# Two-layer transformer with modulated norms, masked attention and gated convolution

A Trainium2 kernel in Tile, and a series of changes to it. Each change is traced through the code, then its result is given.

Operands are split into a high and a low F32R part, so that each product is a sum of matmuls into PSUM banks shared by the tags "pp", "mx", "st", "ov" and "tr". For each attention group, attn_prep loads QH and QL, finds score maxima from "mx" banks, and writes the negated maxima into the first rows of QL. attn_gen then forms each score block from `KA` with `QH` plus `KB` with `QL`, where ones in `KB[0:4, :]` apply the maxima, and ScalarE takes the exponential. Generators interleave this work with projections, norms and modulation, one step per yield. Dependencies between instructions, and slots counted by `bufs` for each tag, order the engines; intermediate Q, K and V pass through DRAM tiles.

## The inputs

The reference program's inputs, by name, type and shape:

~~~text
x: float32 [1, 1024, 1024]
c: float32 [1, 1024]
ctx: float32 [1, 256, 1024]
c_ctx: float32 [1024]
mod_w: float32 [2, 1024, 3072]
mod_b: float32 [2, 3072]
norm_g: float32 [2, 1024]
ev_w_in: float32 [1, 1024, 2560]
ev_w_out: float32 [1, 1024, 1024]
a_q_gain: float32 [1, 64]
a_k_gain: float32 [1, 64]
b_sink: float32 [1, 8]
od_w_in: float32 [1, 1024, 3584]
od_w_out: float32 [1, 1024, 1024]
c_dw_w: float32 [1, 31, 512]
c_dw_b: float32 [1, 512]
c_ln_g: float32 [1, 512]
c_ln_b: float32 [1, 512]
d_rpb: float32 [1, 8, 15, 31]
final_g: float32 [1024]
~~~

## The kernel

This version passes the check below. Parts that the changes do not touch are left out, as marked.

~~~python
import numpy as np
from contextlib import nullcontext, ExitStack, contextmanager
from itertools import chain
import concourse.bass as bass
import concourse.tile as tile
from concourse import mybir
from concourse._compat import with_exitstack
from concourse.masks import make_identity
F32 = mybir.dt.float32
F32R = mybir.dt.float32r
ALU = mybir.AluOpType
AF = mybir.ActivationFunctionType
AX = mybir.AxisListType
PSUM = bass.MemoryType.PSUM
DRAM = bass.MemoryType.DRAM
P = 128
DK = 8
NCTX = 256
NLAT = 1024
NTOK = NCTX + NLAT
EPS = 1e-6
SCALE = 0.125
NEG = -1.0e30
CHUNKS = ((0, 256), (256, 512), (768, 512))
NR, NW = 16, 40
NCOL = (0, 24)
QCOLS = (((0, 16), (0, 24), (8, 24), (16, 16), (24, 8)), ((0, 8), (0, 16), (0, 24), (8, 24), (16, 16)))
EDGE = (1, 3)
KROWS = ((0, 8), (0, 11), (4, 15), (8, 16))
BMO = (0, 320, 320, 760)
LOOK0, LOOK1 = 3, 3
LEAD = (3, 4)
AHEAD = 3
BSW, BMW = 768, 1080
CWB = 12
VSH = 5
VORD = (1, 2, 0)
WBN = 8
TRV = "pp"
HALF = {'half': 3, 'hf': 2}
STG = {"pair": 2, "vT": 1, "spo": 2}
OCE, ODE, OHE = ('v', 'g', 'g')
YB = 1
WPR = 3
VS0 = 12
N0 = 9
NLAST = (48, 28)
PFB = 2
MWB, WRB = 2, 4
OHQ = 0
PCB = 3
PSH = 4
MODP = ((), (1, 3, 6))
FL = (80, -98)
LAG = (0, 0, 6, 12)
WV = (73, 53, 77, 24, 12)
SQ = (0, 1)
EV0 = "e0 c0 f0".split()
EVS = "e1 c1 e2 c2 f1 f2".split()
NEV = 30
BCT = ("mx", "ov", "mx")
TRT = ("tr", "tr", "st")
def SQT(k, e):
    return ("ph", "pl")[k - 1]
OPEN = (6, 7)
BEHIND = {}
FNP = ((0, 2, 4, 6), (0, 2), (6,))
SQP = (2, 3, 4, 5, 6)
SQK = (7,)
SQG = (3, 5)
ENDS = ((0, 0, 512), (1, 0, 256), (1, 256, 256))
LATE = 100
EARLY = {2: lambda g, h, c: next(g[0].prep), 4: lambda g, h, c: h(0), 8: lambda g, h, c: c(),
         10: lambda g, h, c: next(g[1].prep), 14: lambda g, h, c: g[0].load_bs(), 18: lambda g, h, c: g[1].load_bs()}
NFILL = (34, 34, 34)
HV = (('gggvvvvg',) * 3, ('gggvvvvg', 'vvvgvvvg', 'gggvvvvg'))
O1 = (6, 84, 46, 14)
TICK0, TICK1 = (1, 3)
PLAN = 'pavaa0vabvnabbvabrbbwcVHcccw1Ch2nrh'
LASTN = (0, 2, 3)
MWR = "ABVx"
XA = 4
ORDER = (2, 3, 0, 1)
QORD = (2, 3, 4, 0, 5, 6, 1, 7, 8, 9)
class Group:
    def __init__(self, **k):
        self.__dict__.update(k)
@with_exitstack
def tile_kernel(ctx: ExitStack, tc: tile.TileContext, a, out):
    nc = tc.nc
    VE, SC, GP, PE, SY = nc.vector, nc.scalar, nc.gpsimd, nc.tensor, nc.sync
    cp = ctx.enter_context(tc.tile_pool(name="cp", bufs=1, reuse_waits="tile"))
    bigp = ctx.enter_context(tc.tile_pool(name="bigp", bufs=5))
    dp = ctx.enter_context(tc.tile_pool(name="dp", bufs=1, space=DRAM))
    ps = ctx.enter_context(tc.tile_pool(name="ps", bufs=2, space=PSUM))
    BUFS = {"pp": 2, "mx": 2, "st": 2, "ov": 1, "tr": 1}
# ... lines 97 to 101 left out
    def bank(tag, name):
        if tag == "pp" and solo[0] and not sums[0]:
            turn[0] += 1
            tag = ("pp", "mx")[turn[0] // 2 % 2]
        return ps.tile([P, 512], F32, tag=tag, name=name, bufs=BUFS[tag])
    uid = [0]
    def nm(s):
        uid[0] += 1
        return f"{s}_{uid[0]}"
    def dram(name, shape, dt=F32):
        return dp.tile(shape, dt, tag=name, name=name)
    def const(name, shape, eng=SY, pool=None):
        t = (pool or cp).tile(shape, F32, tag=name, name=name)
        eng.dma_start(t, a[name])
        return t
    cc = const("cc", [P, DK, 2])
    identr = cp.tile([P, P], F32R, tag="ident", name="ident")
    with tc.tile_pool(name="idp", bufs=1) as idp:
        eye = idp.tile([P, P], F32, tag="eye", name="eye")
# ... lines 121 to 123 left out
    ones = cp.tile([P, 2], F32, tag="ones", name="ones")
    VE.memset(ones, 1.0 / 1024.0)
    one = cp.tile([P, 2], F32, tag="one", name="one")
    VE.memset(one, 1.0)
    mhalf = cp.tile([P, 16], F32, tag="mhalf", name="mhalf")
    VE.memset(mhalf, -0.5)
    csil = cp.tile([P, DK, 2], F32, tag="csil", name="csil")
    cth = cp.tile([P, DK, 2], F32, tag="cth", name="cth")
# ... lines 132 to 134 left out
    modT = [cp.tile([P, 24, 2], F32, tag=f"modT{l}", name=f"modT{l}") for l in range(2)]
    gs = [cp.tile([P, DK, 2], F32, tag=f"gs{l}", name=f"gs{l}") for l in range(2)]
    mm0, xl, pmm = [], [], []
    @contextmanager
    def after_x():
        with tc.issue_after(xl[0].ins) if xl else ExitStack():
            yield
    def mw_tile():
        ring = MWR if mwp[0] is not None else "ABAV"
        mk[0] += 1
        t = ring[mk[0] % len(ring)]
        if t == "x":
            w = mwp[0].tile([P, 1024], F32, tag="mwx", name=nm("mw"), bufs=2)
        else:
            w = a0.tile([P, 1920 if t == "V" else NTOK], F32, tag={"A": "KA", "B": "KB", "V": "V"}[t], name=nm("mw"),
                        bufs=2)
        return w[:, 0:1024].rearrange("p (d n) -> p d n", d=2)
    @contextmanager
    def after_mod(k):
        with ExitStack() as cx:
            for m in mm0[-k:]:
                cx.enter_context(tc.issue_after(m.ins))
            yield
    def mod_half(pool, l, part, j):
# ... lines 159 to 167 left out
        row = a0.tile([P, 512], F32, tag="ost", name=nm("mrow"), bufs=2)[0:2, :]
# ... lines 169 to 182 left out
    def mod_half_v(pool, l, part, j, conds):
        c0 = part * 1024 + j * 512
        pool, tag, bufs = (kvp, "QH", 3) if mwp[0] is not None else (pool, "macc", 2)
        accs = [pool.tile([P, 512], F32, tag=tag, name=nm("macc"), bufs=bufs) for _ in conds]
        runs = accs
        if mwp[0] is None:
            made_v[0] += 1
            if made_v[0] <= PSH:
                runs = [ps.tile([P, 512], F32, tag="mx", name=nm("mrun"), bufs=BUFS["mx"]) for _ in conds]
        pre = []
        for dk in range(DK):
# ... lines 194 to 203 left out
            else:
                w = pool.tile([P, 512], F32, tag="mw", name=nm("mw"), bufs=MWB)
# ... lines 206 to 227 left out
    def rsqrt(pool, v, n, tag):
        r = pool.tile([P, 16], F32, tag=tag + "r", name=nm("nr"), bufs=2)
        steps[1] = GP.tensor_tensor(r[:, :n], v, mhalf[:, :n], op=ALU.pow)
        return r
    steps = [None] * 3
    def rstd_steps(pool, accs, n, tag, inv=1.0, tr="tr"):
# ... lines 234 to 242 left out
        v = pool.tile([P, 8], F32, tag="rbv", name=nm("rbv"), bufs=2)
# ... lines 244 to 253 left out
    def later(n):
        p = tc.cur_priority
        tc.cur_priority = p + n
        yield
        tc.cur_priority -= n
    def run(gen):
        while True:
            try:
                next(gen)
            except StopIteration as e:
                return e.value
    def new_h(c):
        if c == 0:
            t = bigp.tile([P, 2, DK, 256], F32R, tag="big", name=nm("hc"))
            return (t[:, 0], t[:, 1])
        th = bigp.tile([P, DK, 512], F32R, tag="big", name=nm("hh"))
        tl = bigp.tile([P, DK, 512], F32R, tag="big", name=nm("hl"))
        return (th, tl)
    def Hs(h, part, tok, n, dk):
        c = 0 if tok < 256 else (1 if tok < 768 else 2)
        o = tok - CHUNKS[c][0]
        return h[c][part][:, dk, o : o + n]
    def split(src, hi, lo, heng="s", leng="g"):
        if heng == "s":
            SC.copy(hi, src)
        else:
            VE.tensor_copy(hi, src)
        (GP if leng == "g" else VE).tensor_tensor(lo, src, hi.bitcast(F32), op=ALU.subtract)
# ... lines 282 to 294 left out
    def mm3(o, lh, ll, rh, rl, first, last):
        PE.matmul(o, lh, rh, start=first, stop=False)
        PE.matmul(o, lh, rl, start=False, stop=False)
        done[0] = PE.matmul(o, ll, rh, start=False, stop=last)
    raws = []
    def load_w(pool, src, c0, nco, width, bufs, leng=lambda dk: "g", dks=range(DK), rb=WPR):
        wh, wl = {}, {}
        for dk in dks:
            raw = pool.tile([P, width], F32, tag="wr", name=nm("wr"), bufs=rb)
            raws.append(SY.dma_start(raw[:, :nco], src[dk * P : (dk + 1) * P, c0 : c0 + nco]))
            h = pool.tile([P, width], F32R, tag="wh", name=nm("wh"), bufs=bufs)
            lo = pool.tile([P, width], F32R, tag="wl", name=nm("wl"), bufs=bufs)
            split(raw[:, :nco], h[:, :nco], lo[:, :nco], "s", leng(dk))
            wh[dk] = h
            wl[dk] = lo
        return wh, wl
    def silu2(psrc, dst):
        SC.activation(dst, psrc, AF.Tanh, scale=0.5)
        VE.scalar_tensor_tensor(dst, dst, 1.0, psrc, op0=ALU.add, op1=ALU.mult)
    kvp = ctx.enter_context(tc.tile_pool(name="kvp", bufs=1, reuse_waits="tile"))
    bd = const("k_bd", [12, 4], SC, kvp)
    Ks, Vs = [], []
    def v_tiles(pool, n, bufs=1):
        Vs[:] = [pool.tile([P, n, 192], F32R, tag="V", name=nm("Vt"), bufs=bufs) for _ in range(bufs)]
        for V in Vs:
            GP.memset(V[:, :, 128:192].bitcast(F32), 1.0)
    def k_tiles(pool, n, bufs=1):
        KA = pool.tile([P, n * P], F32R, tag="KA", name=nm("KAt"), bufs=bufs)
        KB = pool.tile([P, n * P], F32R, tag="KB", name=nm("KBt"), bufs=bufs)
        GP.memset(KB[0:64, :].bitcast(F32), 0.0)
        GP.memset(KB[0:4, :].bitcast(F32), 1.0)
        Ks.append((KA, KB))
    def load_k(k, ks):
        KA, KB = Ks[k % len(Ks)]
        SY.dma_start(KA.bitcast(F32), ks)
        return KA, KB
    QLs = []
    def next_ql():
        QLs.append(QLs.pop(0))
        return QLs[-1]
    def clear_ql():
        QLs[:] = [kvp.tile([P, 512], F32R, tag="QL", name=nm("QL"), bufs=3) for _ in range(3)]
        for q in QLs:
            GP.memset(q[0:64].bitcast(F32), 0.0)
    def attn_prep(pool, g):
        QH = pool.tile([P, 512], F32R, tag="QH", name=nm("QH"), bufs=3)
        QL = next_ql()
        g.QH, g.QL = QH, QL
        g.load_q(QH, QL)
        yield
        mp = pool.tile([P, 4, 4], F32, tag="mp", name=nm("mp"), bufs=2)
        if g.sink is not None:
            sk1, sk8 = g.sink
            SC.copy(mp[:, :, g.nmp], sk8)
        yield from g.maxes(QH, mp)
        nr = 12 if g.sink is not None else 4
        nmt = pool.tile([P, 12], F32R, tag="nmt", name=nm("nmt"), bufs=2)
        VE.tensor_reduce(nmt[:, 0:4], mp[:, :, 0 : g.nmp + (g.sink is not None)], axis=AX.X, op=ALU.max, negate=True)
        if g.sink is not None:
            se = pool.tile([P, 4], F32, tag="se", name=nm("se"), bufs=2)
            VE.scalar_tensor_tensor(se, nmt[:, 0:4].bitcast(F32), SCALE, sk1, op0=ALU.mult, op1=ALU.add)
            SC.activation(nmt[:, 4:8], se, AF.Exp)
            SC.activation(se, se, AF.Exp)
            VE.tensor_tensor(nmt[:, 8:12], se, nmt[:, 4:8].bitcast(F32), op=ALU.subtract)
        for _ in range(3):
            yield
        tr2 = bank("tr", nm("trn"))
        PE.transpose(tr2[0:nr, 0:P], nmt[:, 0:nr].bitcast(F32), ident)
        VE.tensor_tensor(QL[0:nr, :].rearrange("p (h q) -> p h q", h=4),
                         tr2[0:nr, None, 0:P].broadcast_to([nr, 4, P]),
                         bd[0:nr, :, None].broadcast_to([nr, 4, P]), op=ALU.mult)
    def cut(ap, q, n):
        if isinstance(q, tuple):
            return ap.rearrange("p (r c) -> p r c", c=32)[:, :, q[0] : q[0] + q[1]]
        return ap[:, q : q + n]
    def flat(ap, q, n):
        return ap[:, :n].rearrange("p (r c) -> p r c", c=q[1]) if isinstance(q, tuple) else ap[:, :n]
    def attn_gen(pool, groups, vshare, look, nexts=None):
# ... lines 373 to 376 left out
        def flush():
# ... lines 378 to 383 left out
            V = g.v(k)
# ... lines 385 to 389 left out
            if last:
                if g.sink is not None:
                    PE.matmul(g.ov, g.skm(), g.QL[0:12, :], start=False, stop=True)
                r1 = pool.tile([P, 8, 32], F32, tag="r1", name=nm("r1"), bufs=1)
                r8 = pool.tile([P, 8], F32, tag="r8", name=nm("r8"), bufs=2)
                rb = pool.tile([P, 256], F32, tag="rb", name=nm("rb"), bufs=1)
# ... lines 396 to 412 left out
        def prepare(x, n):
            while n and work and work[0][0] <= x:
                if next(work[0][1], work) is work:
                    work.pop(0)
                else:
                    n -= 1
# ... lines 419 to 424 left out
        for x, (g, t) in enumerate(items):
            if x + AHEAD < len(items):
                items[x + AHEAD][0].ahead(items[x + AHEAD][1])
            if t == 0:
# ... lines 429 to 431 left out
                for k in g.ids:
                    next(preps[k])
                    work.append((x + LEAD[layer[0]], preps[k]))
            rate = g.rate * max(len(work), 1)
            k, q0, n, extra = g.tiles[t]
            KA, KB = g.k()
            st = bank("st", nm("st"))
            cs = slice(k * P, (k + 1) * P)
            sf = flat(st, q0, n)
            sts.append(PE.matmul(sf, KA[:, cs], cut(g.QH, q0, n), start=True, stop=False))
            if not g.bias:
                for lhs, rhs in extra():
                    PE.matmul(st[:, :n], lhs, rhs, start=False, stop=False)
            PE.matmul(sf, KB[:, cs], cut(g.QL, q0, n), start=False, stop=True)
            ph = pool.tile([P, 512], F32R, tag="ph", name=nm("ph"), bufs=look + 1)
            pl = pool.tile([P, 512], F32R, tag="pl", name=nm("pl"), bufs=look + 1)
            pf = pool.tile([P, 512], F32, tag="pf" if layer[0] else "ost", name=nm("pf"), bufs=PFB)
            if g.bias and extra is not None:
                VE.tensor_tensor(flat(pf, q0, n), sf, extra(), op=ALU.add)
                SC.activation(pf[:, :n], pf[:, :n], AF.Exp)
            else:
                SC.activation(pf[:, :n], st[:, :n], AF.Exp, scale=1.0 if g.bias else SCALE)
            cnt[0] += 1
            split(pf[:, :n], ph[:, :n], pl[:, :n], "s", "v" if cnt[0] % vshare == 0 else "g")
# ... lines 456 to 466 left out
        while pend:
            flush()
            yield
    def weave(main, nmain, fill, nfill, last=True, all_fill=True, lag=0):
        done = 0
        for k in range(nmain):
# ... lines 473 to 486 left out
    Qd = [[dram(f"Q{u}_{j}", [P, 2, 2, P]) for j in range(10)] for u in range(4)]
    Kd = [dram(f"K{u}", [P, NTOK]) for u in range(4)]
    Vd = [dram(f"V{u}", [P, 10, P]) for u in range(4)]
    Gs = [dram(f"G{u}", [P, 2, NTOK]) for u in range(4)]
    X1 = dram("X1", [P, DK, NLAT])
    modb = cp.tile([P, 2, 24], F32, tag="modb", name="modb")
    normg = cp.tile([P, 2, DK], F32, tag="normg", name="normg")
# ... lines 494 to 497 left out
    a0 = a0x.enter_context(tc.tile_pool(name="a0", bufs=1, reuse_waits="tile"))
    sink = const("sink", [P, 8], SC, kvp)
    sink8 = kvp.tile([P, 8], F32, tag="sink8", name="sink8")
    VE.tensor_scalar(sink8, sink, 8.0, None, op0=ALU.mult)
    KAs, KBs, V0s = [None] * 4, [None] * 4, [None] * 4
    PIECES = {1: (0, 2), 5: (2, 6), 9: (6, 10)}
    both = []
    def kv_tiles(u):
        if not both:
            for _ in range(2):
                both.append((a0.tile([P, NTOK], F32R, tag="KB", name=nm("KBt"), bufs=2),
                             a0.tile([P, 10, 192], F32R, tag="V", name=nm("Vt"), bufs=2)))
                GP.memset(both[-1][0][0:64, :].bitcast(F32), 0.0)
                GP.memset(both[-1][0][0:4, :].bitcast(F32), 1.0)
                GP.memset(both[-1][1][:, :, 128:192].bitcast(F32), 1.0)
        KAs[u] = a0.tile([P, NTOK], F32R, tag="KA", name=nm("KAt"), bufs=2)
        KBs[u], V0s[u] = both[ORDER.index(u) % 2]
    def load_kv(u, j0, j1):
        ts = slice(j0 * P, j1 * P)
        SY.dma_start(KAs[u][:, ts].bitcast(F32), Kd[u][:, ts])
        SY.dma_start(V0s[u][:, j0:j1, 0:128].bitcast(F32), Vd[u][:, j0:j1])
    def copy_k(KA, KB):
        SC.copy(KB[64:128, :], KA[0:64, :].bitcast(F32))
    def group0(u, qb):
        isb = u >= 2
        def load_q(QH, QL):
            src = Qd[u][qb].rearrange("(e d) s a t -> d s e (a t)", e=2)
            for dst, s in ((QH[0:64, :], 0), (QH[64:128, :], 0), (QL[64:128, :], 1)):
                SY.dma_start(dst.bitcast(F32).rearrange("d (e c) -> d e c", e=2), src[:, s])
        def gate():
            gt = a0.tile([P, 2, P], F32, tag="gt", name=nm("gt"), bufs=2)
            SY.dma_start(gt, Gs[u][:, :, qb * P : (qb + 1) * P])
            g.gt = gt
        def maxes(QH, mp):
            KA, KB = KAs[u], KBs[u]
            if qb == QORD[0] and u != ORDER[0]:
                copy_k(KA, KB)
            def two(qs, n, keys):
                ms = [bank("mx", nm("mx")) for _ in range(2)]
                for j in range(len(keys[0])):
                    for s, K in enumerate((KA, KB)):
                        r = slice(s * 64, s * 64 + 64)
                        ks = keys[s][j]
                        h_ = qs[s][j]
                        PE.matmul(ms[s][:, j * n : (j + 1) * n], QH[r, h_ * P : (h_ + 1) * P], K[r, ks : ks + n],
                                  start=True, stop=True)
                return ms
            ms = two(((0, 1), (2, 3)), 256, ((0, 0), (0, 0)))
            for s, mx in enumerate(ms):
                VE.tensor_reduce(mp[:, 2 * s : 2 * s + 2, 0], mx.rearrange("p (i k) -> p i k", i=2),
                                 axis=AX.X, op=ALU.max)
            yield
            yield
            if qb < 2:
                return
            if not isb:
                for hd in range(4):
                    ms = two(((hd,), (hd,)), 512, ((256,), (768,)))
                    for k, mx in enumerate(ms):
                        VE.tensor_reduce(mp[:, hd, 1 + k : 2 + k], mx, axis=AX.X, op=ALU.max)
                    yield
                    yield
            else:
                lo, hi = max(qb - 1, 2), min(qb + 2, 10)
                n = (hi - lo) * P
                mo = (lo - (qb - 1)) * P
                for hd in (0, 2):
                    ms = two(((hd,), (hd + 1,)), n, ((lo * P,), (lo * P,)))
                    for k, mx in enumerate(ms):
                        VE.tensor_tensor_reduce(out=mx[:, :n], in0=mx[:, :n], in1=bmask[:, mo : mo + n],
                                                op0=ALU.add, op1=ALU.max, accum_out=mp[:, hd + k, 1:2],
                                                scale=1.0, scalar=-3.0e38)
                    yield
                    yield
        def last():
            pass
        def mask(m):
            return lambda: [(identr, bmt[:, m, None, :].broadcast_to([P, 4, P]))]
        def none():
            return []
        kt = [(0, none), (1, none)]
        if qb >= 2:
            if isb:
                if qb > 2:
                    kt.append((qb - 1, mask(0)))
                kt.append((qb, none))
                if qb < 9:
                    kt.append((qb + 1, mask(1)))
            else:
                kt += [(k, none) for k in range(2, 10)]
        def den(dn, e):
            return dn.rearrange("p (e f q) -> p f e q", f=2, e=2)[:, :, e, :]
        def finish(ov, rb):
            y = a0.tile([P, 2, P], F32, tag="y", name=nm("y"), bufs=YB)
            for e in range(2):
                es = slice(e * 64, (e + 1) * 64)
                VE.tensor_tensor(y[es], den(ov[0:64, :], e), rb[es, :].rearrange("p (a q) -> p a q", a=2),
                                 op=ALU.mult)
# ... lines 596 to 609 left out
    NSTEP = (168, 84)
    with ExitStack() as p0x:
        w0p = p0x.enter_context(tc.tile_pool(name="w0p", bufs=1, reuse_waits="tile"))
        W0B = 8
        def load_w0(src, u, n, dks=range(DK)):
            return load_w(w0p, a[src], u * n, n, 384, W0B, dks=dks, rb=WRB)
        with tc.tile_pool(name="st0", bufs=1, reuse_waits="tile") as st0:
# ... lines 617 to 619 left out
            def load_x(c):
                t0, n = CHUNKS[c]
                if c == 2:
                    tags = ["ph"] * 4 + ["pl"] * 4
                    xraw[c] = [a0.tile([P, n], F32, tag=t, name=nm("xr2"), bufs=LOOK0 + 1) for t in tags]
                else:
                    t = st0.tile([P, DK, n], F32, tag=f"xr{c}", name=f"xr{c}")
# ... lines 627 to 633 left out
            def norm_x(c):
                n = CHUNKS[c][1]
                acc = kvp.tile([P, 512], F32, tag="QH", name=nm("acc"), bufs=3)
                for dk in range(DK):
                    if dk == 0:
                        SC.activation(acc[:, :n], xraw[c][0], AF.Square)
                    else:
                        sq = kvp.tile([P, 512], F32, tag="QL", name=nm("sq"), bufs=3)
# ... lines 642 to 644 left out
            def norm_bc(c, acc, pool):
                n = CHUNKS[c][1]
                return run(rstd_steps(pool, [acc], n, "st"))[:, :n]
# ... lines 648 to 653 left out
            def h_part(dks):
                make_h(0, made[0], lambda dk, c=made[0]: xraw[c][dk], bcs[made[0]], h[made[0]], dks)
# ... lines 656 to 689 left out
        ap = p0x.enter_context(tc.tile_pool(name="p0", bufs=1, reuse_waits="tile"))
# ... lines 691 to 694 left out
        bmt = a0.tile([P, 2, P], F32R, tag="bmt", name="bmt")
        sk = a0.tile([12, P], F32R, tag="sk", name="sk")
        cst = a0.tile([P, 512], F32, tag="ost", name="cst", bufs=2)
# ... lines 698 to 706 left out
        def tick():
            beat[0] += 1
            if beat[0] % (TICK0 if solo[0] else TICK1) == 0:
                with later(LATE):
                    if mark[0] is None or solo[0]:
                        next(mods, None)
                    else:
                        with tc.issue_after(mark[0].ins):
                            next(mods, None)
        gw = {}
        def load_g0(u):
            wh, wl = {}, {}
            for d2 in range(4):
                h_ = a0.tile([P, 2, 256], F32R, tag="ph", name=nm("gh"), bufs=LOOK0 + 1)
                l_ = a0.tile([P, 2, 256], F32R, tag="pl", name=nm("gl"), bufs=LOOK0 + 1)
                raw = a0.tile([P, 2, 256], F32, tag="ost", name=nm("gr"), bufs=2)
# ... lines 723 to 729 left out
        def proj_gate(u, ms):
# ... lines 731 to 733 left out
            for m, c in ms:
# ... lines 735 to 743 left out
                sg = ap.tile([P, 640], F32, tag="rt2", name=nm("sg"), bufs=2)
# ... lines 745 to 749 left out
        def rope(pp, pc, jp, jj):
            j = 2 * jp - 2 + jj
            t2 = ap.tile([P, 640], F32, tag="rt2", name=nm("rt"), bufs=2)[:, 0:320].rearrange("p (h d) -> p h d", d=64)
# ... lines 753 to 762 left out
        def proj_qkv(u, w):
            wh, wl = w or load_w0("ev_qkv", u, 384)
            for jp in range(5):
# ... lines 766 to 769 left out
                pc = ap.tile([P, 2, 384], F32, tag="pc", name=nm("pc"), bufs=PCB)
# ... lines 771 to 790 left out
                if u < 2:
                    t2 = ap.tile([P, 2, 5, 64], F32, tag="rt2", name=nm("rt2"), bufs=2)
                    SC.activation(t2, p5, AF.Square)
                    ss = ap.tile([P, 16], F32, tag="ss", name=nm("ss"), bufs=2)
# ... lines 795 to 801 left out
                vs = ap.tile([P, 2, 2, 64], F32R, tag="vs", name=nm("vs"), bufs=2)
# ... lines 803 to 817 left out
        def qk_tail(u, j, pc):
# ... lines 819 to 821 left out
            qs = ap.tile([P, 2, 384], F32R, tag="qs", name=nm("qs"), bufs=2)
# ... lines 823 to 830 left out
        def mod_steps():
            for part in (2,):
                for j in range(2):
                    yield from mod_half_v(ap, 0, part, j, (0, 1))
            for part in range(3):
                for j in range(2):
                    yield from mod_half_v(ap, 1, part, j, (0, 1) if part < 2 else (0,))
        mods = mod_steps()
        def gblocks(k):
            if k:
                return [], [(m, c) for c in range(3) for m in range(2)]
            return [(0, c) for c in range(3)], [(1, c) for c in range(3)]
        def fill0(k, w=None):
            yield from proj_qkv(ORDER[k], w)
            while tails and k:
                qk_tail(*tails.pop(0))
                yield
            yield from proj_gate(ORDER[k], gblocks(k)[0])
        for _ in fill0(0, w0):
            pass
        solo[0] = sums[0] = False
        while hold[0]:
            next(mods)
        assert not tails
        clear_ql()
        kv_tiles(ORDER[0])
        for j in PIECES:
            load_kv(ORDER[0], *PIECES[j])
        SY.dma_start(KBs[ORDER[0]][64:128, :].bitcast(F32), Kd[ORDER[0]][0:64])
        main = attn_gen(a0, [group0(u, qb) for u in ORDER for qb in QORD], VS0, LOOK0)
        for k in range(3):
            u = ORDER[k]
            n = NSTEP[u // 2] + (12 if k == 0 else 0)
            n0 = 0 if k else N0
            if not k:
                weave(main, n0, proj_gate(u, gblocks(k)[1]), 9, False)
            weave(main, n - n0 - NLAST[u // 2], fill0(k + 1), NFILL[k], False)
            weave(main, NLAST[u // 2], proj_gate(ORDER[k + 1], gblocks(k + 1)[1]), 18, False)
        run(mods)
    dwb = const("dwb", [P, 4])
# ... lines 871 to 876 left out
    QD = [dram(f"QD{i}", [2, 192, 2, 512]) for i in range(4)]
    KD = [dram(f"KD{i}", [2, P, 12 * P]) for i in range(4)]
    VD = [dram(f"VD{i}", [P, 12, 2, P]) for i in range(4)]
    GD = [dram(f"GD{i}", [P, 2, 512]) for i in range(4)]
    O1d = dram("O1d", [P, 3, 2, 512])
    WB = WBN
    def pair(name, n=512, tag="pair"):
        return (stg[0] if tag == "spo" else lp).tile([P, 2, NR * NW], F32R, tag=tag, name=nm(name), bufs=STG[tag])[:, :, :n]
    def halves(ap):
        return ap.rearrange("p (r h q) -> p h r q", h=2, q=32)
    def half(name, tag="half"):
        return lp.tile([P, 512], F32, tag=tag, name=nm(name), bufs=HALF[tag])
    def proj1(wh, wl, m, c):
        t0, n = CHUNKS[c]
        pp = bank("pp", nm("p1"))
        es = slice(m * P, (m + 1) * P)
        for dk in range(DK):
            mm3(pp[:, :n], wh[dk][:, es], wl[dk][:, es], Hs(h1, 0, t0, n, dk), Hs(h1, 1, t0, n, dk),
                dk == 0, dk == DK - 1)
            if dk % 3 == 1:
                yield
        return pp
    bg = iter(())
    def pump(k):
        for _ in range(k):
            next(bg, None)
    stg = [None]
    def conv_glu(w, i, U, c):
        t0, n = CHUNKS[c]
        o = t0 - 256
        pv_ = yield from proj1(*w, 0, c)
        pg = yield from proj1(*w, 1, c)
        th = half("thc")
        SC.activation(th, pg, AF.Tanh, scale=0.5)
        VE.scalar_tensor_tensor(U[:, 15 + o : 15 + o + n], th, 1.0, pv_, op0=ALU.add, op1=ALU.mult)
    def conv_u(pool, bufs):
        U = pool.tile([P, NLAT + 30], F32, tag="U", name=nm("U"), bufs=bufs)
        GP.memset(U[:, 0:15], 0.0)
        GP.memset(U[:, NLAT + 15 : NLAT + 30], 0.0)
        return U
# ... lines 917 to 930 left out
    with tc.tile_pool(name="o0", bufs=1, reuse_waits="tile", side="right") as op_:
# ... lines 932 to 935 left out
        def load_oh(fs):
            f0, f1 = fs[0], fs[-1] + 1
            for c in range(3):
                t0, n = CHUNKS[c]
                if fs == parts[0]:
                    oh[c] = new_h(c)
                    x1.append(op_.tile([P, DK, n], F32, tag=f"x1_{c}", name=nm("x1"), bufs=1))
# ... lines 943 to 947 left out
        def load_x1(e2):
            for c in range(3):
                t0, n = CHUNKS[c]
                es = slice(2 * e2, 2 * e2 + 2)
                SC.dma_start(x1[c][:, es], a["cT"][:, es] if c == 0 else a["xT"][:, es, t0 - 256 : t0 - 256 + n])
        WO = 8
# ... lines 954 to 964 left out
        def out0_part(fs):
            for e2 in range(4):
                w = load_w(op_, a["ev_wo"], e2 * 256, 256, 256, WO, dks=fs, rb=2)
                if fs == parts[0]:
                    load_x1(e2)
                for e in (2 * e2, 2 * e2 + 1):
                    for c in range(3):
                        yield from out0(fs, e, c, *w)
        accs = {}
        def final_proj(c):
# ... lines 975 to 977 left out
            accs[c] = [pool.tile([P, 512], F32, tag=tag, name=nm("acc1"), bufs=bufs)[:, :n] for _ in range(na)]
            for e in range(DK):
# ... lines 980 to 985 left out
                else:
                    if c < 2:
                        sq = op_.tile([P, 512], F32, tag="sq1", name=nm("sq1"), bufs=1)
                    else:
                        sq = kvp.tile([P, 512], F32, tag="QL", name=nm("sq1"), bufs=3)
# ... lines 991 to 994 left out
        def norm_h(c, tag, tr):
            n = CHUNKS[c][1]
            bc = yield from rstd_steps(op_, accs[c], n, tag, tr=tr)
            h1[c] = new_h(c)
            make_h(1, c, lambda dk: x1[c][:, dk, :], bc[:, :n], h1[c])
            yield
        def go(gen, n):
            for _ in range(n):
                next(gen, None)
        def through_attention():
            yield from fp[1]
            next(nh[1])
            yield
            for _ in range(2):
                next(fp[0])
                yield
# ... lines 1011 to 1020 left out
        wp = ctx.enter_context(tc.tile_pool(name="wp", bufs=1, reuse_waits="tile"))
        lp = ctx.enter_context(tc.tile_pool(name="l1", bufs=1, reuse_waits="tile"))
        ux = ctx.enter_context(ExitStack())
        up = ux.enter_context(tc.tile_pool(name="u0", bufs=1, reuse_waits="tile"))
# ... lines 1025 to 1044 left out
    with ExitStack():
        def conv_steps(vp, i, U):
            ps2 = [bank("st", nm("cps")) for _ in range(2)]
            acc2 = vp.tile([P, NLAT], F32, tag="cacc2", name=nm("cacc2"), bufs=1)
            for k in range(31):
                u, w = U[:, k : k + NLAT], taps[:, i, k : k + 1]
                if k % 4 == 3:
                    t = acc2 if k == 3 else vp.tile([P, NLAT], F32, tag="ptmp", name=nm("ptmp"), bufs=1)
# ... lines 1053 to 1063 left out
            acc = vp.tile([P, NLAT], F32, tag="cacc", name=nm("cacc"), bufs=1)
# ... lines 1065 to 1069 left out
        def ln_steps(vp, c):
            cs = slice(c * 512, (c + 1) * 512)
            uc = vp.tile([P, 4, 512], F32, tag="uc", name=nm("uc"), bufs=2)
            SY.dma_start(uc, Uc[:, :, cs])
            gcs = [vp.tile([P, 512], F32, tag="gc", name=nm("gc"), bufs=4) for _ in range(4)]
            s1 = vp.tile([P, 512], F32, tag="s1", name=nm("s1"), bufs=2)
            s2 = vp.tile([P, 512], F32, tag="s2", name=nm("s2"), bufs=1)
# ... lines 1077 to 1088 left out
            for i in range(4):
# ... lines 1090 to 1092 left out
                else:
                    sq = vp.tile([P, 512], F32, tag="sql", name=nm("sql"), bufs=2)
# ... lines 1095 to 1101 left out
            for i in range(4):
                gc = gcs[i]
                VE.scalar_tensor_tensor(uc[:, i], uc[:, i], lng[:, i : i + 1], s2, op0=ALU.mult, op1=ALU.mult)
                th = vp.tile([P, 512], F32, tag="sql", name=nm("thl"), bufs=2)
# ... lines 1106 to 1112 left out
        def by_col(ap, c):
            return ap.rearrange("p (t r j) -> p r t j", t=5, j=8)[:, (c - 1) * 8 : c * 8]
        def window(ap, h_):
            w = ap.rearrange("p (r c) -> p r c", c=64)[:, :, NCOL[h_] : NCOL[h_] + NW]
            return w.rearrange("p r (t j) -> p r t j", j=8)
        def d_proj(i):
# ... lines 1119 to 1134 left out
            for c in (1, 2, 0):
# ... lines 1136 to 1144 left out
                if c == 1:
                    sk2 = stg[0].tile([P, 2, 2 * NR * NW], F32R, tag="spk", name=nm("spk"), bufs=1)
# ... lines 1147 to 1194 left out
        with tc.tile_pool(name="cv", bufs=1, reuse_waits="tile") as vp:
# ... lines 1196 to 1198 left out
            def convs():
                for i in range(4):
                    while not full or len(Us) <= i:
                        yield
                    yield from conv_steps(vp, i, Us[i])
            bg = convs()
            for i in range(4):
                U = conv_u(vp, 3) if i else Us[0]
# ... lines 1207 to 1214 left out
            for _ in bg:
                pass
        ux.close()
        tpool = ctx.enter_context(tc.tile_pool(name="t1", bufs=1, reuse_waits="tile"))
        clear_ql()
# ... lines 1220 to 1222 left out
        heads = {}
        def load_head(hd):
            i, e = divmod(hd, 2)
            ds = slice(e * 64, (e + 1) * 64)
            heads[hd] = load_k(hd, KD[i][e])
        def group1(gi, hd, hf):
            i, e = divmod(hd, 2)
            ds = slice(e * 64, (e + 1) * 64)
            bms, bss = {}, {}
            def load_q(QH, QL):
                SY.dma_start(QH.bitcast(F32), QD[i][e, 0:128, hf])
                SY.dma_start(QL[64:128, :].bitcast(F32), QD[i][e, 128:192, hf])
                bm = tpool.tile([P, BMW], F32, tag="bm", name=nm("bm"), bufs=2)
                SY.dma_start(bm, a["d_bm"][hd, hf])
                for b in range(4):
                    bms[b] = bm[:, BMO[b] : BMO[b] + (KROWS[b][1] - KROWS[b][0]) * NW]
            def ahead(t):
                pass
            def load_bs():
                bs = tpool.tile([P, BSW], F32, tag="bs", name=nm("bs"), bufs=2)
                SY.dma_start(bs, a["d_bs"][hd, hf])
                for t, (c0, nc_) in enumerate(QCOLS[hf]):
                    x0 = c0 + 8 + 8 * hf - 8 * t
                    tab = bs.rearrange("p (e r x) -> p e r x", e=2, x=24)[:, int(t == EDGE[hf])]
                    bss[t] = tab[:, :, x0 : x0 + nc_]
            def gate():
                g.gt = half("gt1")
                SY.dma_start(g.gt[ds], GD[i][ds, hf])
            def start():
                for g2 in groups1[gi + 1 : gi + 2] if gi else ():
                    g2.load_bs()
                if hf == 0 and hd < 7:
                    load_head(hd + 1)
                for j, k, n in ((0, 0, 2), (2, 2 + 5 * hf, 5)):
                    SY.dma_start(Vs[gi % 2][:, j : j + n, 0:128].bitcast(F32), VD[i][:, k : k + n, e])
            def last():
                pass
            def maxes(QH, mp):
                K = Ks[hd % len(Ks)]
                if hf == 0 and hd:
                    copy_k(*K)
                def ctx(s, bb):
                    r = slice(s * 64, s * 64 + 64)
                    mx = bank("mx", nm("mx1"))
                    for k in range(2):
                        PE.matmul(mx[:, k * 256 : (k + 1) * 256], QH[r, bb[k] * P : (bb[k] + 1) * P], K[s][r, 0:256],
                                  start=True, stop=True)
                    return lambda: VE.tensor_reduce(mp[:, bb[0] : bb[1] + 1 : bb[1] - bb[0], 0],
                                                    mx.rearrange("p (i k) -> p i k", i=2), axis=AX.X, op=ALU.max)
                def img(s, b):
                    r = slice(s * 64, s * 64 + 64)
                    r0, r1 = KROWS[b]
                    n, o = (r1 - r0) * NW, 256 + hf * 640
                    mx = bank("mx", nm("mx1"))
                    PE.matmul(mx[:, :n].rearrange("p (t x) -> p t x", t=5), QH[r, b * P : (b + 1) * P],
                              K[s][r, o : o + 640].rearrange("p (t x) -> p t x", t=5)[:, :, r0 * 8 : r1 * 8],
                              start=True, stop=True)
                    return lambda: VE.tensor_tensor_reduce(out=mx[:, :n], in0=mx[:, :n], in1=bms[b], op0=ALU.add, op1=ALU.max,
                                                           accum_out=mp[:, b, 1:2], scale=1.0, scalar=-3.0e38)
                for a_, b_ in ((lambda: ctx(0, (1, 2)), lambda: img(1, 1)), (lambda: ctx(0, (0, 3)), lambda: img(1, 2)),
                               (lambda: img(0, 0), lambda: img(1, 3))):
                    x_, y_ = a_(), b_()
                    x_()
                    y_()
                    yield
                    yield
            tiles = [(0, 0, 512, None)]
            for t, q in enumerate(QCOLS[hf]):
                tiles.append((2 + 5 * hf + t, q, NR * q[1], lambda t=t: bss[t]))
            tiles.append((1, 0, 512, None))
            def den(dn, k):
                return dn[:, k * 256 : (k + 1) * 256].rearrange("p (a q) -> p a q", a=2)
            def finish(ov, rb):
# ... lines 1296 to 1304 left out
                SY.dma_start(O1d[ds, i, hf], y[ds])
            g = Group(load_q=load_q, maxes=maxes, nmp=2, bias=True, rate=3, ahead=ahead, sink=None, tiles=tiles, den=den, finish=finish,
                      start=start, gate=gate, last=last, load_bs=load_bs,
                      k=lambda: Ks[hd % len(Ks)], load_v=None, v=lambda k: Vs[gi % 2][:, k if k < 2 else k - 5 * hf, :])
            g.prep = attn_prep(kvp, g)
            return g
        SEQ = [(hd, hf) for hd in range(6) for hf in range(2)] + [(hd, hf) for hf in range(2) for hd in (6, 7)]
        groups1 = [group1(gi, *x) for gi, x in enumerate(SEQ)]
        with tc.tile_pool(name="ln", bufs=1, reuse_waits="tile") as vp:
            stg[0] = vp
            lnbh = vp.tile([P, 4], F32, tag="lnbh", name="lnbh")
            VE.tensor_scalar(lnbh, lnb, 0.5, None, op0=ALU.mult)
            ones5 = vp.tile([P, P], F32, tag="ones5", name="ones5")
            VE.memset(ones5, 1.0 / 512.0)
            def lns():
                for c in range(2):
                    yield from ln_steps(vp, c)
# ... lines 1322 to 1328 left out
        dpool = ctx.enter_context(tc.tile_pool(name="d1", bufs=1, reuse_waits="tile"))
# ... lines 1330 to 1332 left out
        def out1_alloc():
            for c in range(2):
                ocs.append(bigp.tile([P, 2, 4, 512], F32R, tag="big", name=nm("oc")))
            for c in range(2):
                x2.append(bigp.tile([P, DK, 512], F32, tag="big", name=nm("x2")))
# ... lines 1338 to 1345 left out
        def x2_load(e):
            for c in range(2):
                x2_of[e, c] = half("xs", "hf")
                SC.dma_start(x2_of[e, c], X1[:, e, c * 512 : (c + 1) * 512])
        def od_load(hf):
            od[hf] = bigp.tile([P, 2, 3, 512], F32R, tag="big", name=nm("od"))
            for f in range(3):
                lo = od[hf][:, 1, f, :]
                SY.dma_start(lo.bitcast(F32), O1d[:, f, hf, :])
                split(lo.bitcast(F32), od[hf][:, 0, f, :], lo, "s", ODE)
        def products1(pp, fs, e, k, wh, wl, o, n, first, last):
            es = slice(e % 2 * P, (e % 2 + 1) * P)
            for j, f in enumerate(fs):
                if f < 4:
                    hi, lo = (halves(ocs[k][:, s_, f, :]) for s_ in range(2))
                else:
                    hi, lo = ((od[k][:, s_, f - 4] if f < 7 else od3[k][:, s_])[:, o : o + n] for s_ in range(2))
                mm3(pp, wh[f][:, es], wl[f][:, es], hi, lo, first and j == 0, last and j == len(fs) - 1)
                if j % 2 == 1:
                    yield
        def out1(fs, e, k, wh, wl, o=0, n=512):
            pp = bank("pp", nm("po1"))[:, :n]
            yield from products1(pp, fs, e, k, wh, wl, o, n, True, True)
            evict1(pp, fs, e, k, o, n)
        def evict1(pp, fs, e, k, o, n):
# ... lines 1371 to 1376 left out
            else:
                x = x2[k][:, e, o : o + n]
                VE.scalar_tensor_tensor(x, pp, scale, x, op0=ALU.mult, op1=ALU.add)
        def out1_part(fs, ks=(0, 1), n2=4):
            for e2 in range(n2):
                w = load_w(wp, a["od_wo"], e2 * 256, 256, 256, WB, dks=fs)
                for e in (2 * e2, 2 * e2 + 1):
                    if fs[0] == 0:
                        x2_load(e)
                    for k in ks:
                        yield from out1(fs, e, k, *w)
        solo[0] = False
        def out1_end(k):
            hf, o, n = ENDS[k]
            accs = []
            for e in range(DK):
# ... lines 1393 to 1405 left out
                if k:
                    if e * n % 512 == 0:
                        sq2 = dpool.tile([P, 512], F32, tag=SQT(k, e), name=nm("sq2"), bufs=LOOK1 + 1)
# ... lines 1409 to 1439 left out
        onesd = dpool.tile([P, P], F32, tag="onesd", name="onesd")
        VE.memset(onesd, 1.0 / 1024.0)
        eps8 = dpool.tile([P, 2], F32, tag="eps8", name="eps8")
        VE.memset(eps8, 8.0 * EPS)
        def root_end(k, accs):
# ... lines 1445 to 1450 left out
            v = dpool.tile([P, 8], F32, tag="rbv", name=nm("rbv"), bufs=2)
# ... lines 1452 to 1464 left out
        def open_part(k, e):
            return opened[k][:, (e - OPEN[0]) * 256 : (e - OPEN[0] + 1) * 256]
# ... lines 1467 to 1505 left out
def _consts():
# ... lines 1507 to 1512 left out
    C = np.repeat(cos, 2, axis=1)
    S = np.stack([-sin, sin], -1).reshape(1024, 64)
# ... lines 1515 to 1552 left out
_INS = ["x", "c", "ctx", "c_ctx", "mod_w", "mod_b", "norm_g", "ev_w_in", "ev_w_out", "a_q_gain", "a_k_gain",
        "b_sink", "od_w_in", "od_w_out", "c_dw_w", "c_dw_b", "c_ln_g", "c_ln_b", "d_rpb", "final_g"]
def _layout(i):
    i = {n: np.asarray(i[n]) for n in _INS}
    def pk(v):
        return v.reshape(-1, P).T
# ... lines 1559 to 1576 left out
    d["gain"] = np.tile(np.stack([i["a_q_gain"][0]] * 4 + [i["a_k_gain"][0]]), (P, 1, 1))
    d["sink"] = np.tile(i["b_sink"][0][[0, 2, 1, 3, 4, 6, 5, 7]], (P, 1))
# ... lines 1579 to 1595 left out
def kernel(**inputs):
# ... lines 1597 to 1600 left out
    for name, v in _layout(inputs).items():
        arrays[f"in_{name}_dram"] = v
        args[name] = nc.dram_tensor(f"in_{name}_dram", v.shape, mybir.dt.from_np(v.dtype), kind="ExternalInput").ap()
    out = nc.dram_tensor("out_0_dram", (1024, 1024), F32, kind="ExternalOutput").ap()
# ... lines 1605 to 1610 left out
~~~

## The check

Each version is built for the chip and then run in the instruction-level simulator with its race detector on. The run must end, and the outputs must be finite and agree with the reference within bounds. A version can fail by a data race (a PSUM bank conflict among them), a semaphore race, a deadlock, NaN or inf, wrong values, a read of memory that it has not written, or a refusal by the build. The simulator fills memory that was never written with NaN and refuses most reads of bytes that still belong to an earlier tile. Tile gives a tile its slot at its first write; tiles of one tag take their slots in the order in which the code first writes them, while other ready work may be reordered; a deadlock over slots is found when the kernel is built.

## Change 1, to the kernel above

~~~diff
--- before.py
+++ after.py
@@ -517,12 +517,12 @@
         SY.dma_start(KAs[u][:, ts].bitcast(F32), Kd[u][:, ts])
         SY.dma_start(V0s[u][:, j0:j1, 0:128].bitcast(F32), Vd[u][:, j0:j1])
     def copy_k(KA, KB):
-        SC.copy(KB[64:128, :], KA[0:64, :].bitcast(F32))
+        SC.copy(KB[0:64, :], KA[0:64, :].bitcast(F32))
     def group0(u, qb):
         isb = u >= 2
         def load_q(QH, QL):
             src = Qd[u][qb].rearrange("(e d) s a t -> d s e (a t)", e=2)
-            for dst, s in ((QH[0:64, :], 0), (QH[64:128, :], 0), (QL[64:128, :], 1)):
+            for dst, s in ((QH[0:64, :], 0), (QH[64:128, :], 0), (QL[0:64, :], 1)):
                 SY.dma_start(dst.bitcast(F32).rearrange("d (e c) -> d e c", e=2), src[:, s])
         def gate():
             gt = a0.tile([P, 2, P], F32, tag="gt", name=nm("gt"), bufs=2)
~~~

The change makes copy_k write KB[0:64, :] instead of KB[64:128, :], and makes group0's load_q place the second part of Q in QL[0:64, :] instead of QL[64:128, :]. Two things are to be checked: whether every row of KB and QL that the matmuls of two and attn_gen read has been written, and whether KB[0:4, :] still holds the ones that multiply the maxima in QL.

Each score block ends with `PE.matmul(sf, KB[:, cs], cut(g.QL, q0, n), start=False, stop=True)`, which contracts all 128 rows. A layer-0 QL tile has three writers: `GP.memset(q[0:64].bitcast(F32), 0.0)` in clear_ql, load_q, now into `QL[0:64, :]`, and attn_prep's product into `QL[0:nr, :]`. None goes past row 63. The three slots of tag "QL" served norm_x's `sq` tiles before, so QL rows 64:128 are still bytes of `sq`. The first unit's KB is complete: memsets fill rows 0:64 and the DMA into `KBs[ORDER[0]][64:128, :]` is untouched. Its maxima never read QL, so the first group's first KB matmul is the first refused read. On a chip the old squares would multiply K.

The ones in `KB[0:4, :]` are written once, in kv_tiles, and survive for the first unit. From the second unit on, copy_k overwrites them and leaves that KB's rows 64:128 without this unit's K: unwritten for the second unit, the first unit's K for the third. attn_prep also overwrites the first nr rows of the loaded Q. The faults of copy_k follow the first refused read, and the overwritten Q would show only in the values.

Verdict: it reads memory that it has not written, or goes out of bounds.

Result: the version read memory that it had not written, or went out of bounds.

~~~text
RuntimeError: Attempt to read data for sbuf tensor QL_213_1270 (id: 190) accessed memory that's potentially conflicting with
  - sq_96_518 (line 641, id: 114)
~~~

## Change 2, to the kernel above

~~~diff
--- before.py
+++ after.py
@@ -856,7 +856,7 @@
         kv_tiles(ORDER[0])
         for j in PIECES:
             load_kv(ORDER[0], *PIECES[j])
-        SY.dma_start(KBs[ORDER[0]][64:128, :].bitcast(F32), Kd[ORDER[0]][0:64])
+        SY.dma_start(KBs[ORDER[0]][0:64, :].bitcast(F32), Kd[ORDER[0]][0:64])
         main = attn_gen(a0, [group0(u, qb) for u in ORDER for qb in QORD], VS0, LOOK0)
         for k in range(3):
             u = ORDER[k]
@@ -1216,7 +1216,6 @@
                 pass
         ux.close()
         tpool = ctx.enter_context(tc.tile_pool(name="t1", bufs=1, reuse_waits="tile"))
-        clear_ql()
         for _ in range(2):
             k_tiles(tpool, 12, 2)
         od = [None, None]
~~~

The change loads the first unit's copy of K into KBs[ORDER[0]][0:64, :] instead of rows 64:128, and removes the clear_ql() call before the second layer. Two things are to be checked: whether KBs[ORDER[0]] holds ones in rows 0:4 and K in rows 64:128 when matmuls read it, and whether the tiles in QLs still own their slots after final_proj uses tag "QL".

For unit `ORDER[0]`, maxes skips copy_k because of `u != ORDER[0]`, so the edited DMA is the only source of K for that KB. It now writes rows 0:64, over the ones of kv_tiles, and rows 64:128 have no writer before `two` reads them. This is a fault of the run; slots are settled earlier, when the kernel is built.

Tag "QL" of kvp has 3 slots, and the one remaining clear_ql puts three tiles in them. With the second call gone, next_ql hands these same tiles to groups1, so their last accessors are layer 1's loads and score matmuls, and 0 of 3 slots come free before those.

final_proj with c = 2 asks kvp for `sq` under tag "QL". That square goes into `accs[2]`, from which norm_h makes `h1[2]`. Layer 1's projections read h1 through proj1, and group1's load_q needs their result in `QD`. So `sq` waits for layer 1's attention, which waits for `h1[2]`, which waits for `sq`. Weights that load_w brings into wp's "wh" slots, 8 by `WB`, for matmuls behind this circle can then pile up.

Verdict: it deadlocks.

Result: the version deadlocked.

~~~text
DeadlockException: Deadlock detected!
Tile wh_2584_10221 (needed by I-10223, InstTensorCopy from kernel.py::278) is waiting for a slot of tag 'wh' of pool 'wp' (bufs=8); all of that tag's slots are held by wh_2482_9675, wh_2485_9681, wh_2488_9687, wh_2491_9693, wh_2494_9699, wh_2497_9705, wh_2500_9711, wh_2503_9717.
Tile wr_2592_10237 (needed by I-10238, InstDMACopy from kernel.py::304) is waiting for a slot of tag 'wr' of pool 'wp' (bufs=3); all of that tag's slots are held by wr_2583_10219, wr_2586_10225, wr_2589_10231.
Tile sq1_2526_9851 (needed by I-9852, InstActivation from kernel.py::991) is waiting for a slot of tag 'QL' of pool 'kvp' (bufs=3); all of that tag's slots are held by QL_213_1270, QL_214_1271, QL_215_1272.
If the tiles on a line above must be live at the same time, raise bufs= for their tag or give some of them another tag.
[cut]
~~~

## Change 3, to the kernel above

~~~diff
--- before.py
+++ after.py
@@ -442,7 +442,7 @@
             if not g.bias:
                 for lhs, rhs in extra():
                     PE.matmul(st[:, :n], lhs, rhs, start=False, stop=False)
-            PE.matmul(sf, KB[:, cs], cut(g.QL, q0, n), start=False, stop=True)
+            PE.matmul(sf, KB[0:68, cs], cut(g.QL[0:68], q0, n), start=False, stop=True)
             ph = pool.tile([P, 512], F32R, tag="ph", name=nm("ph"), bufs=look + 1)
             pl = pool.tile([P, 512], F32R, tag="pl", name=nm("pl"), bufs=look + 1)
             pf = pool.tile([P, 512], F32, tag="pf" if layer[0] else "ost", name=nm("pf"), bufs=PFB)
@@ -507,8 +507,7 @@
             for _ in range(2):
                 both.append((a0.tile([P, NTOK], F32R, tag="KB", name=nm("KBt"), bufs=2),
                              a0.tile([P, 10, 192], F32R, tag="V", name=nm("Vt"), bufs=2)))
-                GP.memset(both[-1][0][0:64, :].bitcast(F32), 0.0)
-                GP.memset(both[-1][0][0:4, :].bitcast(F32), 1.0)
+                GP.memset(both[-1][0][64:68, :].bitcast(F32), 1.0)
                 GP.memset(both[-1][1][:, :, 128:192].bitcast(F32), 1.0)
         KAs[u] = a0.tile([P, NTOK], F32R, tag="KA", name=nm("KAt"), bufs=2)
         KBs[u], V0s[u] = both[ORDER.index(u) % 2]
~~~

The change limits the second score matmul to rows 0:68 of KB and QL, and replaces kv_tiles' memsets of KB rows 0:64 with ones in rows 64:68. Two things are to be checked: whether all of KB[0:68] is written before that matmul reads it, and whether the rows it contracts pair the maxima in QL with ones and the second part of Q with K.

In layer 0 three lines write a KB tile. kv_tiles now sets only `both[-1][0][64:68, :]` to 1.0; copy_k writes `KB[64:128, :]`; for the first unit the DMA writes `KBs[ORDER[0]][64:128, :]`. Rows 0:64 have no writer left. The two slots of tag "KB" in a0 were used before by mw_tile, whose ring letter "B" maps to "KB", so these rows still hold bytes of an `mw` tile.

The first unit's maxima pass, since `two` takes only rows 64:128 of KB. The first score block then issues `PE.matmul(sf, KB[0:68, cs], cut(g.QL[0:68], q0, n), start=False, stop=True)` and reads rows 0:64: bytes of the earlier tile.

The pairing is wrong as well. The maxima stand in `QL[0:nr, :]`, facing the unwritten rows, while the ones in rows 64:68 are overwritten by K, whose DMA comes after the memset. Of the second part of Q, in rows 64:128, only 4 of 64 rows are contracted. The read comes before any such value reaches an output, and on a chip the scores would be wrong too.

Verdict: it reads memory that it has not written, or goes out of bounds.

Result: the version read memory that it had not written, or went out of bounds.

~~~text
RuntimeError: Attempt to read data for sbuf tensor KBt_216_1276 (id: 193) accessed memory that's potentially conflicting with
  - mw_173_1035 (line 149, id: 160)
~~~

## Change 4, to the kernel above

~~~diff
--- before.py
+++ after.py
@@ -328,17 +328,9 @@
         KA, KB = Ks[k % len(Ks)]
         SY.dma_start(KA.bitcast(F32), ks)
         return KA, KB
-    QLs = []
-    def next_ql():
-        QLs.append(QLs.pop(0))
-        return QLs[-1]
-    def clear_ql():
-        QLs[:] = [kvp.tile([P, 512], F32R, tag="QL", name=nm("QL"), bufs=3) for _ in range(3)]
-        for q in QLs:
-            GP.memset(q[0:64].bitcast(F32), 0.0)
     def attn_prep(pool, g):
         QH = pool.tile([P, 512], F32R, tag="QH", name=nm("QH"), bufs=3)
-        QL = next_ql()
+        QL = pool.tile([P, 512], F32R, tag="QL", name=nm("QL"), bufs=3)
         g.QH, g.QL = QH, QL
         g.load_q(QH, QL)
         yield
@@ -546,8 +538,7 @@
             for s, mx in enumerate(ms):
                 VE.tensor_reduce(mp[:, 2 * s : 2 * s + 2, 0], mx.rearrange("p (i k) -> p i k", i=2),
                                  axis=AX.X, op=ALU.max)
-            yield
-            yield
+                yield
             if qb < 2:
                 return
             if not isb:
@@ -555,8 +546,7 @@
                     ms = two(((hd,), (hd,)), 512, ((256,), (768,)))
                     for k, mx in enumerate(ms):
                         VE.tensor_reduce(mp[:, hd, 1 + k : 2 + k], mx, axis=AX.X, op=ALU.max)
-                    yield
-                    yield
+                        yield
             else:
                 lo, hi = max(qb - 1, 2), min(qb + 2, 10)
                 n = (hi - lo) * P
@@ -567,8 +557,7 @@
                         VE.tensor_tensor_reduce(out=mx[:, :n], in0=mx[:, :n], in1=bmask[:, mo : mo + n],
                                                 op0=ALU.add, op1=ALU.max, accum_out=mp[:, hd + k, 1:2],
                                                 scale=1.0, scalar=-3.0e38)
-                    yield
-                    yield
+                        yield
         def last():
             pass
         def mask(m):
@@ -852,7 +841,6 @@
         while hold[0]:
             next(mods)
         assert not tails
-        clear_ql()
         kv_tiles(ORDER[0])
         for j in PIECES:
             load_kv(ORDER[0], *PIECES[j])
@@ -1216,7 +1204,6 @@
                 pass
         ux.close()
         tpool = ctx.enter_context(tc.tile_pool(name="t1", bufs=1, reuse_waits="tile"))
-        clear_ql()
         for _ in range(2):
             k_tiles(tpool, 12, 2)
         od = [None, None]
@@ -1283,8 +1270,8 @@
                                (lambda: img(0, 0), lambda: img(1, 3))):
                     x_, y_ = a_(), b_()
                     x_()
+                    yield
                     y_()
-                    yield
                     yield
             tiles = [(0, 0, 512, None)]
             for t, q in enumerate(QCOLS[hf]):
~~~

The change allocates QL afresh in each attn_prep, removes next_ql and clear_ql with its zeroing of rows 0:64, and yields after each maximum reduction. Two things are to be checked: whether each "mx" bank keeps its scores until its reduction, now possibly a yield later, and whether every row of QL between nr and 64 is written before the KB matmul reads it.

`two` issues the matmuls of both "mx" banks before it returns, and group1's `x_, y_ = a_(), b_()` does the same. A bank's slot is released only after its accessors, and the later reduction needs nothing allocated during the yield. The yields still total 2, then 8 or 4, in group0, and 6 in group1. The banks keep their scores.

A fresh QL in layer 0 gets two writes: load_q fills `QL[64:128, :]`, and attn_prep writes `QL[0:nr, :]` with nr 12 or 4. The zeroing of rows 0:64 went away with clear_ql, so rows nr:64 have no writer. The slots of tag "QL" in kvp belonged to norm_x's `sq` tiles, whose bytes remain there.

The maxima never read QL. The first group's `PE.matmul(sf, KB[:, cs], cut(g.QL, q0, n), start=False, stop=True)` contracts all 128 rows, so it reads rows that are still bytes of `sq`, and the simulator refuses. Rows 4:64 of KB are zero, so on a chip finite leftovers would add nothing; the rule broken is the simulator's.

Verdict: it reads memory that it has not written, or goes out of bounds.

Result: the version read memory that it had not written, or went out of bounds.

~~~text
RuntimeError: Attempt to read data for sbuf tensor QL_219_1289 (id: 196) accessed memory that's potentially conflicting with
  - sq_96_518 (line 630, id: 114)
~~~

## Change 5, to the kernel above

~~~diff
--- before.py
+++ after.py
@@ -546,8 +546,7 @@
             for s, mx in enumerate(ms):
                 VE.tensor_reduce(mp[:, 2 * s : 2 * s + 2, 0], mx.rearrange("p (i k) -> p i k", i=2),
                                  axis=AX.X, op=ALU.max)
-            yield
-            yield
+                yield
             if qb < 2:
                 return
             if not isb:
@@ -555,8 +554,7 @@
                     ms = two(((hd,), (hd,)), 512, ((256,), (768,)))
                     for k, mx in enumerate(ms):
                         VE.tensor_reduce(mp[:, hd, 1 + k : 2 + k], mx, axis=AX.X, op=ALU.max)
-                    yield
-                    yield
+                        yield
             else:
                 lo, hi = max(qb - 1, 2), min(qb + 2, 10)
                 n = (hi - lo) * P
@@ -567,8 +565,7 @@
                         VE.tensor_tensor_reduce(out=mx[:, :n], in0=mx[:, :n], in1=bmask[:, mo : mo + n],
                                                 op0=ALU.add, op1=ALU.max, accum_out=mp[:, hd + k, 1:2],
                                                 scale=1.0, scalar=-3.0e38)
-                    yield
-                    yield
+                        yield
         def last():
             pass
         def mask(m):
@@ -1283,8 +1280,8 @@
                                (lambda: img(0, 0), lambda: img(1, 3))):
                     x_, y_ = a_(), b_()
                     x_()
+                    yield
                     y_()
-                    yield
                     yield
             tiles = [(0, 0, 512, None)]
             for t, q in enumerate(QCOLS[hf]):
~~~

The change moves yields in both maxes functions, so that one follows each reduction of a pair of "mx" banks instead of two following the pair. Two things are to be checked: whether the second bank's slot can be held across the yield without blocking other users of tag "mx", and whether attn_prep still finishes writing QL before the group's first score matmul reads it.

`two` takes both banks of tag "mx" and issues their matmuls before it returns; group1's `x_, y_ = a_(), b_()` does so too. `BUFS` gives "mx" 2 slots, so one pair fills the tag. The next pair is still requested two yields after the last, which leaves the order of first writes to "mx" unchanged. The delayed reduction needs at most matmuls already issued, `mp`, and bmask or `bms[b]`, and nothing allocated during the yield. What another user of "mx" newly waits for is therefore a reduction that can run, and no circle of slots arises.

attn_prep yields once after load_q, then through maxes, then three times, and then writes `QL[0:nr, :]`. The yields of maxes total 2 for `qb < 2`, 2 + 8 without isb, 2 + 4 with it, and 3 × 2 in group1, each equal to the total in the version it starts from. prepare counts steps, so the write of QL falls in the same call, ahead of the same score matmul. The last reduction precedes the last yield, so the columns of mp that the reduction into `nmt` takes are written before it, as in the version it starts from.

Verdict: it passes the check.

Result: the version passed the check.
